# A change to a kernel

A Trainium2 kernel in raw Bass. Each change is traced through the code before it is run; then its result is given, and at the end why.

## The inputs

From the reference program:

~~~python
D_MODEL = 1024
BATCH = 1
SEQ = 1024
DEPTH = 1
ATT_HEADS = 8
ATT_HEAD_DIM = 64
ATT_WIDTH = ATT_HEADS * ATT_HEAD_DIM
Q_BLOCK = 128
FORGET_BIAS_CENTER = 2.0
GM_GROUPS = 4
GM_GROUP_DIM = 128
GM_WIDTH = GM_GROUPS * GM_GROUP_DIM
GM_CHUNK = 128
PEER_HEADS = 8
PEER_KEY_DIM = 256
PEER_HALF = PEER_KEY_DIM // 2
N_KEYS = 128
N_EXPERTS = N_KEYS * N_KEYS
PEER_TOPK = 16
PEER_TOK_BLOCK = 128
IN_COLS = 3 * ATT_WIDTH + ATT_HEADS + 2 * GM_WIDTH + 2 * D_MODEL
SPLIT_POINTS = (ATT_WIDTH, 2 * ATT_WIDTH, 3 * ATT_WIDTH, 3 * ATT_WIDTH + ATT_HEADS,
                3 * ATT_WIDTH + ATT_HEADS + 2 * GM_WIDTH,
                3 * ATT_WIDTH + ATT_HEADS + 2 * GM_WIDTH + D_MODEL)
EPS = 1e-6
kernel_name = "fox_gmlp_peer_adaln_hybrid"
_drawn_inputs = setup_inputs
def setup_inputs(seed: int = 0) -> dict:
    key = jax.random.key(seed)
    ks = jax.random.split(key, 20)
    nrm = jax.random.normal
    L, D = DEPTH, D_MODEL
    return {
        "x": nrm(ks[0], (BATCH, SEQ, D), jnp.float32),
        "c": nrm(ks[1], (BATCH, D), jnp.float32),
        "w_mod": nrm(ks[2], (L, D, 6 * D), jnp.float32) * (0.5 * D ** -0.5),
        "b_mod": nrm(ks[3], (L, 6 * D), jnp.float32) * 0.02,
        "norm1_g": 1.0 + 0.05 * nrm(ks[4], (L, D), jnp.float32),
        "w_in": nrm(ks[5], (L, D, IN_COLS), jnp.float32) * D ** -0.5,
        "b_forget": FORGET_BIAS_CENTER + 0.5 * nrm(ks[6], (L, ATT_HEADS), jnp.float32),
        "ln_v_g": 1.0 + 0.05 * nrm(ks[7], (L, GM_WIDTH), jnp.float32),
        "w_spatial": nrm(ks[8], (L, GM_GROUPS, GM_CHUNK, GM_CHUNK), jnp.float32) * GM_CHUNK ** -0.5,
        "b_spatial": 1.0 + 0.1 * nrm(ks[9], (L, GM_GROUPS, GM_CHUNK), jnp.float32),
        "w_branch_a": nrm(ks[10], (L, ATT_WIDTH, D), jnp.float32) * ATT_WIDTH ** -0.5,
        "w_branch_b": nrm(ks[11], (L, GM_WIDTH, D), jnp.float32) * GM_WIDTH ** -0.5,
        "w_out": nrm(ks[12], (L, D, D), jnp.float32) * D ** -0.5,
        "norm2_g": 1.0 + 0.05 * nrm(ks[13], (L, D), jnp.float32),
        "w_query": nrm(ks[14], (L, D, PEER_HEADS * PEER_KEY_DIM), jnp.float32) * D ** -0.5,
        "sub_keys": nrm(ks[15], (L, PEER_HEADS, 2, N_KEYS, PEER_HALF), jnp.float32) * PEER_HALF ** -0.5,
        "expert_u": nrm(ks[16], (L, N_EXPERTS, D), jnp.float32) * D ** -0.5,
        "expert_v": nrm(ks[17], (L, N_EXPERTS, D), jnp.float32) * PEER_HEADS ** -0.5,
        "final_g": 1.0 + 0.05 * nrm(ks[18], (D,), jnp.float32),
    }
def setup_inputs(seed=0):
    import zlib
    import numpy as np
    out = dict(_drawn_inputs(seed))
    spreads = {}
    factors = {'b_mod': 3.358,
     'norm1_g': 4.522,
     'b_forget': 2.716,
     'ln_v_g': 8.0,
     'b_spatial': 4.318,
     'norm2_g': 14.066}
    for name, (base, spread) in spreads.items():
        noise = np.random.default_rng([zlib.crc32(name.encode()), seed]).standard_normal(out[name].shape)
        drawn = base * np.exp(spread * noise) if base else spread * noise
        out[name] = __import__('jax').numpy.asarray(drawn.astype(out[name].dtype))
    for name, factor in factors.items():
        out[name] = (out[name] * factor).astype(out[name].dtype)
    return out
~~~

## The kernel

This version passes the check below. Parts that the changes do not touch are left out, as marked.

~~~python
from contextlib import ExitStack
import concourse.bass as bass
from concourse import mybir
F32 = mybir.dt.float32
F32R = mybir.dt.float32r
BF16 = mybir.dt.bfloat16
F16 = mybir.dt.float16
U32 = mybir.dt.uint32
ALU = mybir.AluOpType
ACT = mybir.ActivationFunctionType
AX = mybir.AxisListType
P = 128
D = 1024
SEQ = 1024
KD = D // P
TT = SEQ // P
HALF = 512
NH, DH = 8, 64
AW = NH * DH
GG, GD = 4, 128
GW = GG * GD
PH, TOPK, NKEYS = 8, 16, 128
# ... lines 23 to 30 left out
GATHERED = 3
DENSE = SEQ - GATHERED * P
HD = DENSE // 2
# ... lines 34 to 37 left out
RETRIEVE = "retrieve"
# ... lines 39 to 45 left out
        self.bank = [self.psum[:, n, :] for n in range(8)]
    def sem(self, name, lasting=False):
        stack, sems = {False: (self.early, self.early_sems), RETRIEVE: (self.second, self.second_sems)}.get(lasting, (None, None))
        s = (stack or self.ctx).enter_context(self.nc.semaphore(name))
        if stack:
            sems.append(s)
        return s
# ... lines 53 to 68 left out
    def at(self, name, kb, shape, dt=F32):
        return self.nc.alloc_sbuf_tensor_at(name, shape, dt, offset=BASE + int(kb * KB))
# ... lines 71 to 80 left out
        self.hi = core.at(name + "_hi", kb_hi, shape, F32R)
        self.lo = core.at(name + "_lo", kb_lo, shape, F32R)
class Part:
    def __init__(self, halves, at):
        self.hi, self.lo = halves.hi[:, at], halves.lo[:, at]
# ... lines 86 to 88 left out
    def __init__(self, core, tag, raw, hi, lo, cw=CW, free=4, lasting=False):
# ... lines 90 to 97 left out
        self.loaded = core.sems(f"{tag}_loaded", 2, lasting)
        self.hi_done = core.sems(f"{tag}_hi_done", 2, lasting)
        self.lo_done = core.sems(f"{tag}_lo_done", 2, lasting)
        self.products = core.sem(f"{tag}_products", lasting)
        self.evicted = core.sem(f"{tag}_evicted", lasting)
    def load(self, sp, s, i, parts, ahead=False):
# ... lines 104 to 106 left out
        for k, src in parts:
# ... lines 108 to 121 left out
    def produced(self, unit):
        return unit + 1 + self.FREE + 1
    def channels_unit(self, nc, pe, bank, s, nb, x, half, unit, kbs=range(KD), xk=0):
# ... lines 125 to 156 left out
        self.ss_done, self.ms_done, self.root_done, self.rstd_done, self.turned, self.affine, self.halved = (
            core.sem(f"{tag}_{n}") for n in ("ss_done", "ms_done", "root_done", "rstd_done", "turned", "affine", "halved"))
# ... lines 159 to 166 left out
        at = slice(half * TT // 2, (half + 1) * TT // 2)
        nc.scalar.activation(self.root[:, at], self.ss[:, at], ACT.Sqrt).then_inc(self.root_done, 1)
    def invert(self, nc, dve, half):
        at = slice(half * TT // 2, (half + 1) * TT // 2)
# ... lines 171 to 188 left out
        self.nc, self.core, self.t, self.ring, self.w_query, self.sub_keys_t, self.h = nc, core, t, ring, w_query, sub_keys_t, h
# ... lines 190 to 212 left out
    U = 8
    NC = D // CW
    def __init__(self, nc, core, t, x, w_a, w_b, w_out, y, yb_hi, yb_lo, m, h2, x2_dram, begin):
        self.nc, self.core, self.t, self.begin = nc, core, t, begin
# ... lines 217 to 224 left out
        self.gate = [core.at(f"mg_gate{b}", 184 + 8 * b, [P, 2, SEQ]) for b in range(2)]
# ... lines 226 to 234 left out
        self.loaded, self.hi_done, self.lo_done = core.sems("mg_loaded", 2), core.sem("mg_hi_done"), core.sem("mg_lo_done")
        self.products, self.evicted = core.sem("mg_products"), core.sem("mg_evicted")
# ... lines 237 to 243 left out
        self.x2_done, self.squared, self.averaged, self.rooted, self.xn_done, self.turned, self.affine, self.halved = (
            core.sem(f"ro_{n}") for n in ("x2_done", "squared", "averaged", "rooted", "xn_done", "turned", "affine", "halved"))
# ... lines 246 to 270 left out
        at = self.out_columns(c) * CW
# ... lines 272 to 385 left out
        c, b, half, side = self.units[n]
        to, k = slice(half * HALF, (half + 1) * HALF), 2 * half
# ... lines 388 to 453 left out
        c, b, half, side = self.units[n]
# ... lines 455 to 464 left out
        ops = [(a[:, k0 + k, b * P:(b + 1) * P], v[k]) for a, v in ((w.lo, hi), (w.hi, lo), (w.hi, hi)) for k in range(4)]
# ... lines 466 to 482 left out
        def turn(tile):
            pe.wait_ge(self.xn_done, tile + 1)
            if tile >= 2:
                pe.wait_ge(self.affine, tile - 1)
            for k in range(KD):
                last = nc.tensor.transpose(self.core.bank[4 + 2 * (tile % 2) + k // 4][:, (k % 4) * P:(k % 4 + 1) * P],
                                           self.xn[tile % 2][:, k * P:(k + 1) * P], self.t.ident[:])
            last.then_inc(self.turned, 1)
# ... lines 491 to 524 left out
def front(nc, core, t, x, c_in, small, b_forget, norm, ring, ring_g, w_in, w_mod_first, w_mod_rest, w_spatial, b_spatial,
          h, u_t, gv, v, yb_hi, yb_lo, y, middle, retrieve_ahead):
    staged = [core.at(f"pj_staged{k}", 160 + 2 * k, [P, HALF]) for k in range(4)]
    WM = 3
# ... lines 529 to 540 left out
    FIRST = 4
# ... lines 542 to 549 left out
    stored, qk_hi = core.sems("pj_stored", 4, True), core.sem("pj_qk_hi")
    ws_in, bs_in, wm_in = core.sem("gm_ws_in"), core.sem("gm_bs_in"), core.sems("gm_wm_in", FIRST)
    turned, var_done, root_done, wt_done, vn_done, mixed, read = (
        core.sem(f"gm_{n}") for n in ("turned", "var_done", "root_done", "wt_done", "vn_done", "mixed", "read"))
# ... lines 554 to 587 left out
    AHEAD_GATES = 2
    def place(u):
        return u // TT, u // TT % 2, TT - 1 - u % TT
# ... lines 591 to 600 left out
        half = 1 - n // 4
# ... lines 602 to 605 left out
    with nc.Block() as block:
# ... lines 607 to 706 left out
        def _(dve):
# ... lines 708 to 762 left out
            def mod_tile(m):
                for b in (2 * m, 2 * m + 1):
# ... lines 765 to 767 left out
                    else:
                        src, row = wm[(b - FIRST) % WM], silu_rest
# ... lines 770 to 946 left out
        def _(pe):
# ... lines 948 to 950 left out
            def turn(n):
                k, half = norm_units[n]
                norm.scaled(pe, half)
                if n >= 3:
                    pe.wait_ge(norm.affine, n - 2)
                for tt in range(4):
                    last = nc.tensor.transpose(core.bank[4 + n % 3][:, tt * P:(tt + 1) * P],
                                               norm.xn[:, half * 4 + tt, k * P:(k + 1) * P], t.ident[:])
                last.then_inc(norm.turned, 1)
# ... lines 960 to 1012 left out
            def gate_ops(g):
                n, half = g // 2, g % 2
                ops = [(w[:, kb, :], hh[:, kb, half * HALF:(half + 1) * HALF])
                       for w, hh in passes(ring_g.halves[n % 2], h) for kb in range(KD)]
                return [(g, m, len(ops), lhsT, rhs) for m, (lhsT, rhs) in enumerate(ops)]
            def gate(pe, ops):
# ... lines 1019 to 1058 left out
            def weigh(m, r):
# ... lines 1060 to 1066 left out
                base = m % 2 * 2 * P
# ... lines 1068 to 1087 left out
            for m in range(PAIRS):
# ... lines 1089 to 1091 left out
                if m + AHEAD_GATES < 2 * GATE_SLOTS:
                    fill, ops = gate, gate_ops(m + AHEAD_GATES)
                else:
                    k = 2 * (m + AHEAD_GATES - 2 * GATE_SLOTS)
                    fill, ops = middle.merge, middle.merge_ops(k) + middle.merge_ops(k + 1)
# ... lines 1097 to 1118 left out
        def _(act):
# ... lines 1120 to 1134 left out
            def affine(n):
# ... lines 1136 to 1138 left out
                src = core.bank[4 + n % 3][:]
# ... lines 1140 to 1167 left out
            for n, (kind, col, c, per) in enumerate(slots):
# ... lines 1169 to 1173 left out
                for j in range(per):
# ... lines 1175 to 1195 left out
                    else:
                        use = 4 * c + j
                        wait(act, stored[use % 2], 16 * (use // 2))
# ... lines 1199 to 1213 left out
            def evict_gate(r):
                act.wait_ge(ring_g.products, ring_g.produced(r))
                act.wait_ge(stored[r % 2], 16 * (QK_USES + r // 2))
# ... lines 1217 to 1230 left out
            def raise_v(hd):
                if hd == 0:
                    act.wait_ge(ring.lo_done[LAST % 2], LAST // 2 + 2)
                elif hd == 1:
                    act.wait_ge(v_split, 2)
                    for j in (2, 3):
                        act.wait_ge(stored[j], 16 * QK_USES)
# ... lines 1238 to 1293 left out
        def _(pool):
            nc.gpsimd.memset(t.ident[:], 0.0).then_inc(idsem, 1)
            nc.gpsimd.memset(t.mask[:], 0.0).then_inc(idsem, 1)
            nc.gpsimd.memset(t.tri[:], 1.0).then_inc(idsem, 1)
            nc.gpsimd.iota(t.iota16[:], pattern=[[1, TOPK]], base=0, channel_multiplier=0,
                           allow_small_or_imprecise_dtypes=True)
            pool.wait_ge(idsem, 3)
            nc.gpsimd.affine_select(out=t.ident[:], in_=t.ident[:], compare_op=ALU.not_equal, fill=1.0, base=0,
                                    pattern=[[-1, P]], channel_multiplier=1).then_inc(consts, 1)
            nc.gpsimd.affine_select(out=t.mask[:], in_=t.mask[:], compare_op=ALU.is_ge, fill=NEG, base=0,
                                    pattern=[[-1, P]], channel_multiplier=1).then_inc(consts, 1)
            nc.gpsimd.affine_select(out=t.tri[:], in_=t.tri[:], compare_op=ALU.is_ge, fill=0.0, base=0,
                                    pattern=[[1, P]], channel_multiplier=-1).then_inc(consts, 1)
            for use in range(2 * QK_USES):
                c, j = use // 4, use % 4
                rows_at = slice(c * CW + (j % 2) * P, c * CW + (j % 2 + 1) * P)
                pool.wait_ge(qk_hi, use + 1)
                pool.dma_start(t.qk_dram[0, rows_at, (j // 2) * HALF:(j // 2 + 1) * HALF], staged_r[use % 2][:].bitcast(F32)).then_inc(stored[use % 2], 16)
                pool.wait_ge(ring.evicted, first[QK + c] + j + 1 + ring.FREE)
                pool.dma_start(t.qk_dram[1, rows_at, (j // 2) * HALF:(j // 2 + 1) * HALF],
                               staged_r[2 + use % 2][:].bitcast(F32)).then_inc(stored[2 + use % 2], 16)
            for r in range(2 * GATE_SLOTS):
                pool.wait_ge(ring_g.evicted, r + 1 + ring_g.FREE)
                pool.dma_start(t.gate_dram[(r // 2) * P:(r // 2 + 1) * P, (r % 2) * HALF:(r % 2 + 1) * HALF],
# ... lines 1318 to 1327 stand in the diff
        self.u_columns = expert_u_t
        self.u_rows = expert_u[0].rearrange("(i j) d -> j i d", j=NKEYS)
        self.dram = core.dram("ahead_dram", [self.BLOCKS, P, 2, HD])
        self.un_in, self.stored = core.sems("ah_un_in", 2, True), core.sems("ah_stored", 2, True)
        self.turned, self.hi_out, self.left, self.lo_out, self.hidden, self.gelued = (
            core.sem(f"ah_{n}", True) for n in ("turned", "hi_out", "left", "lo_out", "hidden", "gelued"))
# ... lines 1334 to 1373 stand in the diff
    def lower_columns(self, eng, unit_of, n):
        m = self.place(n)
        eng.wait_ge(self.raised, n + 1)
        unit_of.tensor_tensor(self.ut_lo[m], self.un[m][:], self.ut_hi[m].bitcast(F32), ALU.subtract).then_inc(self.lowered, 1)
    def load(self, sp, n, m):
# ... lines 1379 to 1393 stand in the diff
                kb = 4 * q + k
                last = self.nc.tensor.matmul(self.turn_bank[q][:, k * P:(k + 1) * P], self.un[m][:, kb * P:(kb + 1) * P], self.t.ident[:],
                                             start=k == 0, stop=k == 3, is_transpose=True, skip_group_check=True)
            last.then_inc(self.turned, 1)
    def leave(self, pe, n, m):
        for q in range(2):
            pe.wait_ge(self.hi_out, (n - self.HEADS) * 2 + (q + 1))
            self.nc.tensor.matmul(self.turn_bank[q].rearrange("p (k n) -> p k n", k=4), self.t.minus[:], self.ut(self.ut_hi, m, q),
                                  start=False, stop=True, skip_group_check=True).then_inc(self.left, 1)
    def hide(self, pe, n, m, half):
        if n < self.HEADS:
            pe.wait_ge(self.lowered, n + 1)
# ... lines 1406 to 1416 stand in the diff
            act.wait_ge(self.turned, (n - self.HEADS) * 2 + (q + 5))
            act.wait_ge(self.hidden, n * 2 + 2)
            self.nc.scalar.activation(self.ut(self.ut_hi, m, q), self.turn_bank[q].rearrange("p (k n) -> p k n", k=4),
                                      ACT.Copy).then_inc(self.hi_out, 1)
    def lower(self, act, n, m):
        for q in range(2):
            act.wait_ge(self.left, (n - self.HEADS) * 2 + (q + 1))
            self.nc.scalar.activation(self.ut(self.ut_lo, m, q), self.turn_bank[q].rearrange("p (k n) -> p k n", k=4),
                                      ACT.Copy).then_inc(self.lo_out, 1)
    def gelu(self, act, n, half, first=False):
        act.wait_ge(self.hidden, n * 2 + (half + 5))
# ... lines 1428 to 1433 stand in the diff
    def prime_scalar(self, act):
        act.sem_inc(self.lo_out, 2)
        act.sem_inc(self.gelued, 2)
def retrieve(block, nc, core, t, ring, begin, w_query, h, pick_i, pick_j, gate, ahead):
# ... lines 1438 to 1443 left out
    hots = core.at("rt_hots", 64, [P, 2 * TT * TOPK, TOPK], BF16)[:]
    hot = [hots[:, p * TT * TOPK:(p + 1) * TT * TOPK, :] for p in range(2)]
# ... lines 1446 to 1453 stand in the diff
    lowest, spare = core.at("rt_lowest", 202.5, [P, TT]), core.at("rt_spare", 202.75, [P, 8])
    placed, apart, hot_done, picked = (core.sem(f"rt_{n}", lasting=RETRIEVE) for n in ("placed", "apart", "hot_done", "picked"))
# ... lines 1456 to 1462 left out
    settled = core.sem("rt_settled", lasting=RETRIEVE)
    U = 4
    JOBS, FIRST_JOB = ahead.IN_HEADS, ahead.FIRST
    @block.sync
    def _(sp):
# ... lines 1468 to 1474 left out
        query_weights(5)
        for n in range(ahead.HEADS):
# ... lines 1477 to 1500 stand in the diff
        ring.split_lo(nc.gpsimd, pool, 1, 0, U)
        def decode(h, s):
            pl, (a, b) = place[:].rearrange("p t k -> p (t k)"), (ab[s][:, 0, :], ab[s][:, 1, :])
# ... lines 1504 to 1521 left out
            pool.drain()
            nc.gpsimd.tensor_scalar(b, b, 0.0, None, ALU.max)
# ... lines 1524 to 1543 stand in the diff
                                        ALU.mult).then_inc(picked, 1)
        ring.split_lo(nc.gpsimd, pool, 0, 1, 2 * U)
# ... lines 1546 to 1554 stand in the diff
        def units(d, half, j):
            ring.channels_unit(nc, pe, core.bank[j % 2], d % 2, j % 2, h, half, d * U + j)
        def scores(h, half):
            if h in (0, begin.FIRST_KEYS // 2) and half == 0:
                pe.wait_ge(sk_in[0 if h == 0 else 1], 16)
            pe.wait_ge(q_copied, h * U + 2 * half + 2)
            for m in range(2 * half, 2 * half + 2):
                pe.wait_ge(sc_copied, 4 + h * U + m - 1)
# ... lines 1563 to 1567 left out
        for d in range(PH):
            n = d - FIRST_JOB
            job = 0 <= n < JOBS
# ... lines 1571 to 1579 left out
            if job:
                ahead.hide(pe, n, n % 2, 1)
            scores(d, 1)
# ... lines 1583 to 1589 stand in the diff
        def exponentials(h):
            act.wait_ge(ranked, h + 1)
            nc.scalar.activation(lowest[:], best[:, :, 0], ACT.Copy, scale=-1.0)
            act.drain()
            for tt in range(TT):
                ins = nc.scalar.activation(gate[:, tt, h * TOPK:(h + 1) * TOPK], best[:, tt, :], ACT.Exp,
                                           bias=lowest[:, tt:tt + 1], accum_out=esum[:, tt, h:h + 1])
            ins.then_inc(exped, 1)
        def apart_squared(h, p):
            act.wait_ge(apart, h * 2 + (p + 1))
            nc.scalar.activation(hot[p], hot[p], ACT.Square)
            act.drain()
        def one_hot_side(h, p):
            nc.scalar.activation(hot[p], hot[p], ACT.Relu, scale=-1.0, bias=1.0).then_inc(hot_done, 1)
# ... lines 1604 to 1607 left out
        def queries(d, j):
            act.wait_ge(ring.products, ring.produced(d * U + j))
# ... lines 1610 to 1612 left out
        def score(d, half):
            if d >= 2 and half == 0:
                act.wait_ge(searched, d - 1)
            for m in range(2 * half, 2 * half + 2):
                act.wait_ge(scored, d * U + m + 1)
                nc.scalar.activation(sc[d % 2][:, 2 * m:2 * m + 2, :, :].rearrange("p t q k -> p (t q k)"), core.bank[4 + m % 2],
                                     ACT.Copy).then_inc(sc_copied, 1)
        def chunk(d, exps=None):
            n = d - FIRST_JOB
            job = 0 <= n < JOBS
            if 0 < d < PH - 1:
                ring.split_hi(nc, act, (d + 1) % 2, (d + 1) // 2, d * U)
            queries(d, 0)
# ... lines 1626 to 1643 stand in the diff
        chunk(1)
# ... lines 1645 to 1671 stand in the diff
            for r in range(len(values)):
                nc.vector.max(top[r][:, 0:8], values[r])
# ... lines 1674 to 1763 left out
        def normalise():
            dve.wait_ge(exped, PH)
# ... lines 1766 to 1781 left out
        dve.drain().then_inc(settled, 1)
        normalise()
        dve.drain().then_inc(settled, 1)
    return settled
class Scatter:
    G = 16
    def __init__(self, nc, core, t, ahead):
        self.nc, self.core, self.t, self.ahead = nc, core, t, ahead
        G, B = self.G, t.WB
        self.NG, self.GROUPS, self.TILES = B // G, DENSE // G, DENSE // B
        self.JOBS = ahead.BLOCKS - ahead.HEADS
# ... lines 1793 to 1799 stand in the diff
            for k, n in enumerate(("hj", "hi", "hg", "hl")))
        self.hot_g = [hot_g0, hot_g1]
        self.w = [core.at(f"sc_w{s}", 64 - 64 * s, [P, NKEYS, B]) for s in range(2)]
# ... lines 1803 to 1844 stand in the diff
            for g in range(GATHERED):
                nc.scalar.activation(g_gate[:, :, g], gate[:, TT - GATHERED + g, :], ACT.Copy)
        @block.vector
        def _(dve):
            for g in range(GATHERED):
                tile = TT - GATHERED + g
                last = nc.vector.scalar_tensor_tensor(out=g_row[:, :, g], in0=pick_i[:, tile, :], scalar=float(NKEYS),
# ... lines 1852 to 1859 stand in the diff
    def vector(self, dve, then):
        nc = self.nc
        keys = self.iota[:].unsqueeze(1).to_broadcast([P, self.G // 2, NKEYS, 2])
        for g in range(self.GROUPS):
            s = g % 2
# ... lines 1865 to 1871 stand in the diff
                dve.wait_ge(self.laid, 2)
            nc.vector.tensor_tensor(self.hot_i[s][:], keys, self.pairs(self.it, g), ALU.is_equal)
            if g == 0:
                dve.wait_ge(self.rounded, 1)
# ... lines 1876 to 1881 left out
    def tensor(self, pe, then):
        nc, ahead = self.nc, self.ahead
        ahead.leave(pe, *self.job(0))
        for g in range(self.GROUPS):
            pe.wait_ge(self.hot_dve, g + 1)
            for q in range(self.G // 4):
                if g >= 1:
                    pe.wait_ge(self.evicted, 4 * (g - 1) + q + 1)
                for tt in range(4):
                    pair, one = (q * 4 + tt) // 2, tt % 2
# ... lines 1892 to 1897 left out
            if k < self.JOBS and g % 3 < 2:
                ahead.hide(pe, *self.job(k), g % 3)
# ... lines 1900 to 1906 stand in the diff
    def scalar(self, act, then, between):
        ahead = self.ahead
        for g in range(self.GROUPS):
            tile = g // self.NG
            s = tile % 2
            if g % self.NG == 0 and tile >= 2:
                act.wait_ge(self.stored[s], tile // 2 * 16)
# ... lines 1914 to 1929 left out
    def store(self, eng, tile, first=0, end=NKEYS // 2, done=None):
        eng.dma_start(self.t.w_dram[first:end, :, tile:tile + 1, :].rearrange("c j b n -> j c (b n)"),
                      self.w[tile % 2][:, 2 * first:2 * end, :].rearrange("p (c e) t -> p c (e t)", e=2)).then_inc(
                          done or self.stored[tile % 2], 16)
    def stored_first(self, eng):
        eng.wait_ge(self.stored[0], (self.TILES + 1) // 2 * 16)
        eng.wait_ge(self.stored[1], (self.TILES // 2 - 1) * 16)
        eng.wait_ge(self.first_stored, 16)
    def sync(self, sp, then):
        ahead = self.ahead
        sp.wait_ge(self.turned, 2)
        sp.wait_ge(self.based, 1)
# ... lines 1942 to 1953 left out
    def stored_all(self, eng):
        for s in range(2):
            eng.wait_ge(self.stored[s], self.TILES // 2 * 16)
        eng.wait_ge(self.rows_stored, 16)
def experts(block, nc, core, t, expert_u, expert_u_t, expert_v, h, h_rows, acc, g_row, g_gate, ahead, scatter, end):
# ... lines 1959 to 1966 left out
    ROWS = 2 * GATHERED
    SLOTS = 2 * ROWS
    un = core.at("ex_un", 188, [P, 2, KD, P])
# ... lines 1970 to 1979 left out
    first_out = [[core.at(f"ex_first{j}{n}", kb + 1.25 * n, [P, HD]) for n in range(4)] for j, kb in enumerate((180, 172))]
    FIRST_TURN = scatter.GROUPS - scatter.NG
    FIRST_PARTS = ((1, 2), (3, 4), (5, 6, 7), (8, 9), (10, 11), (12, 13), (14, 15, 16), (17, 18), (19, 20), (21, 22), (23, 24, 25), (26, 27))
# ... lines 1983 to 1990 stand in the diff
    h_rows_in = core.sem("ex_h_rows_in")
    u_row_in, v_row_in = core.sems("ex_u_row_in", 3), core.sems("ex_v_row_in", 3)
    u_hi, u_lo, v_hi, v_lo, hidden, gelued, weighed, c_hi, c_lo, summed, added = (
        core.sem(f"ex_{n}") for n in ("u_hi", "u_lo", "v_hi", "v_lo", "hidden", "gelued", "weighed", "c_hi", "c_lo",
                                      "summed", "added"))
    row_used, dot_gelued, pre_in, cleared, indexed, carried = (
        core.sem(f"ex_{n}") for n in ("row_used", "dot_gelued", "pre_in", "cleared", "indexed", "carried"))
# ... lines 1998 to 2029 left out
    def rows_in(c, k):
        return c * 32 + 16 * (k // 3 + 1)
# ... lines 2032 to 2035 left out
    def load_u(sp, i, j, first=False):
# ... lines 2037 to 2039 left out
        sp.dma_start(un[:, 0:n].rearrange("p e k x -> p (e k x)"),
                     expert_u_t[bass.ds(c, 1), :, 0:n, :].rearrange("c p e f -> p (c e f)")).then_inc(un_in, 16)
# ... lines 2042 to 2049 left out
    def load_pre(sp, i, second=False):
        sp.wait_ge(c_lo, i * (4 * PERIOD) + ((16 if second else 8) + PRIME))
        n = i + (ahead.EVERY - LATE) if second else i
        for half in range(2):
# ... lines 2054 to 2061 left out
    def _(sp):
# ... lines 2063 to 2080 left out
        for half in range(2):
            sp.wait_ge(ahead.stored[half], ahead.BLOCKS * 16)
        scatter.stored_all(sp)
        def step(i, j):
# ... lines 2085 to 2094 left out
        sp.wait_ge(hidden, ALL_HIDDEN)
# ... lines 2096 to 2099 left out
    def _(pool):
        u_all, v_all = expert_u[0], expert_v[0]
        def gather(all_rows, to, s, col, done):
            nc.gpsimd.indirect_dma_start(to[:], None, all_rows, bass.IndirectOffsetOnAxis(row[s][:, col:col + 1], 0)).then_inc(done, 16)
        def refill(c, s, slot, all_rows, to, col, done):
            pool.wait_ge(row_used, c * SLOTS + slot)
            if slot == 1:
                pool.wait_ge(indexed, c + 2)
            pool.sem_inc(carried, 1)
            gather(all_rows, to[col % 3], s, col, done[col % 3])
        def rows(c, s, last=False):
            for k in range(3):
                refill(c, s, 2 * k + 1, u_all, u_row, 3 + k, u_row_in)
                refill(c, s, 2 * k + 2, v_all, v_row, k, v_row_in)
            for k in range(3):
                if not last:
                    refill(c, s, 2 * k + 7, u_all, u_row, ROWS + k, u_row_in)
                refill(c, s, 2 * k + 8, v_all, v_row, 3 + k, v_row_in)
        pool.wait_ge(scatter.copied, 4 * (scatter.GROUPS - 1))
        pool.wait_ge(indexed, 1)
        pool.sem_inc(carried, 1)
        for k in range(3):
            gather(u_all, u_row[k], 2, k, u_row_in[k])
        pool.wait_ge(scatter.copied, 4 * scatter.GROUPS)
        with pool.Fori(0, NSTEP // 2 - 1) as i:
            for s in range(2):
                rows(i * 2 + s, s)
        rows(NSTEP - 2, 0)
        rows(NSTEP - 1, 1, last=True)
        end.gpsimd(pool)
    @block.tensor
    def _(pe):
# ... lines 2132 to 2134 left out
        def hide(n, bank):
            e, half = n // 2, n % 2
            ops = [(ut(a, e, k), b[:, k, half * HD:(half + 1) * HD])
                   for a, b in ((h.lo, h.hi), (h.hi, h.lo), (h.hi, h.hi)) for k in range(KD)]
            for m, (lhsT, rhs) in enumerate(ops):
                last = nc.tensor.matmul(core.bank[bank][:, 0:HD], lhsT, rhs, start=m == 0, stop=m == len(ops) - 1)
            last.then_inc(hidden, 1)
        def share(s, odd, tt, out, kept, v):
            ops = [(a[s if e < 2 else odd][e % 2][:, tt * P:(tt + 1) * P], b(e))
# ... lines 2144 to 2159 left out
        def step(i, j, held, hiding=True, v=in_turn, odd=1):
# ... lines 2161 to 2174 left out
            banks = share_banks(j, units(j + 2) if hiding else 4)
# ... lines 2176 to 2208 left out
    def _(act):
# ... lines 2210 to 2239 left out
        def upper_block(i, j, e, last=False):
# ... lines 2241 to 2246 left out
        def gelu(i, j, banks):
            for n in range(4):
                if n < units(j):
                    act.wait_ge(hidden, before(i, j, n + 1 + PRIME))
                    if n < 2:
                        act.wait_ge(c_lo, i * (4 * PERIOD) + (4 * j + (n - 1 if j % 2 else n - 3) + PRIME))
                    elif j % 2 == 0:
                        act.wait_ge(c_lo, i * (4 * PERIOD) + (4 * j + n - 1 + PRIME))
                    nc.scalar.activation(x(j, n)[:], core.bank[banks[n]][:, 0:HD], ACT.Gelu_apprx_tanh).then_inc(gelued, 1)
                if j % 2 == 0 and n % 2:
                    upper_block(i, j, n // 2)
# ... lines 2258 to 2267 left out
        def prepare_rows(r, half, s, n=2 * ROWS):
# ... lines 2269 to 2271 left out
        def step(i, j, splitting=False, hides=None, parts=None):
# ... lines 2273 to 2303 left out
        for half in range(2):
# ... lines 2305 to 2333 left out
        for half in range(2):
# ... lines 2335 to 2340 left out
    def _(dve):
# ... lines 2342 to 2373 left out
        def lower_block(i, j, e, last=False):
# ... lines 2375 to 2400 left out
        def pair(c, k, first=False):
# ... lines 2402 to 2406 left out
        def shares(i, j, banks, splitting=0, part=None, first=False):
# ... lines 2408 to 2477 left out
        def step(i, j, parts=None, first=False):
# ... lines 2479 to 2508 left out
        def add(j, n):
            to = acc[:, KEPT + n, j % 2 * HALF:(j % 2 + 1) * HALF]
            dve.wait_ge(summed, (NI * PERIOD + j) * NU + (n + 1 + PRIME))
            banks = share_banks(1, units(3)) if j == 1 else share_banks(j)
# ... lines 2513 to 2528 left out
        self.nc, self.core, self.t, self.final_g, self.acc, self.out = nc, core, t, final_g, acc, out
        self.xs = core.at("fi_xs", 40, [P, 2, HALF])
        self.products = [core.at(f"fi_product{k}", 148 + 2 * k, [P, HALF]) for k in range(2)]
# ... lines 2532 to 2539 left out
        self.summed, self.rooted, self.normed, self.stored = (core.sem(f"fi_{n}") for n in ("summed", "rooted", "normed", "stored"))
# ... lines 2541 to 2589 left out
        whole, half = slice(0, D), (slice(0, HALF), slice(HALF, D))
# ... lines 2591 to 2645 left out
        core = Core(nc, ctx)
# ... lines 2647 to 2661 left out
        ring = WeightRing(core, "pj", (112, 120), (128, 136), (144, 152))
# ... lines 2663 to 2682 left out
        pick_i, pick_j, gate = (core.at(f"pick{k}", 184 + 4 * k, [P, TT, P]) for k in range(3))
        ahead = Ahead(nc, core, t, expert_u, expert_u_t, h2)
# ... lines 2685 to 2712 left out
    turned = np.asarray(inputs["w_mod"])[0].T.reshape(6, KD, P, D)
# ... lines 2714 to 2723 left out
~~~

## The check

Each version is built for the chip and then run in the instruction-level simulator with its race detector on. The run must end, and the outputs must be finite and agree with the reference within bounds. A version can fail by a data race, a semaphore race, a deadlock, NaN or inf, wrong values, a read of memory that it has not written, or a refusal by the build. The simulator fills memory that was never written with NaN and refuses most reads of bytes that still belong to an earlier tile. The race detector takes semaphore waits and drains, with what follows from them, as order. Queue order serves between TensorE's matmuls and transposes, except in the row-tile case below; on another engine it does not order a compute instruction's write after an earlier compute instruction's read, whatever the distance. It also counts as data races, when nothing orders them, two engines on one PSUM bank and 32-partition quadrant, reads included; two matmuls from different row tiles of one tiling mode into one bank and quadrant; and two Pool instructions in which different Q7 cores both read or both write the same 16 partitions, the cores being counted from each operand's start partition. A wait on an engine's compute instruction covers its earlier compute instructions. Most reads of SBUF or PSUM bytes last written under another tensor's name are refused, padding included.

## Change 1, to the kernel above

~~~diff
--- before.py
+++ after.py
@@ -1318,10 +1318,10 @@
                                staged[r % 2][:]).then_inc(stored[r % 2], 16)
             middle.gpsimd(pool)
 class Ahead:
-    FIRST, IN_HEADS, IN_TAIL = 2, 6, 6
+    FIRST, IN_HEADS, IN_TAIL = 2, 6, 7
     HEADS = IN_HEADS + IN_TAIL
     EVERY = NKEYS // 8
-    EXTRA = 8
+    EXTRA = 9
     BLOCKS = EVERY + EXTRA
     def __init__(self, nc, core, t, expert_u, expert_u_t, h):
         self.nc, self.core, self.t, self.h = nc, core, t, h
@@ -1334,40 +1334,51 @@
         self.raised, self.lowered = core.sem("ah_raised", RETRIEVE), core.sem("ah_lowered", RETRIEVE)
     def place_heads(self):
         at = self.core.at
-        self.un = [at(f"ah_un_rt{m}", (136, 140, 160, 164)[m], [P, KD, P]) for m in range(4)]
+        self.un = [at(f"ah_un_rt{m}", kb, [P, KD, P]) for m, kb in enumerate((136, 140, 160, 164, 8, 24, 72))]
         self.g = [at(f"ah_g_rt{m}", kb, [P, HD]) for m, kb in enumerate((22.5, 196))]
-        self.ut_hi, self.ut_lo = ([at(f"ah_{n}{m}", kb + 4 * m, [P, KD, P], F32R)[:] for m in range(2)] + [
-            hh[:, :, DENSE + m * P:DENSE + (m + 1) * P] for m in range(2)] for n, kb, hh in (("hi", 88, self.h.hi), ("lo", 136, self.h.lo)))
+        self.ut_hi, self.ut_lo = ([at(f"ah_{n}{m}", kb, [P, KD, P], F32R)[:] for m, kb in enumerate(places)] for n, places in (
+            ("hi", (88, 92, 168, 172, 12, 28, 76)), ("lo", (136, 140, 160, 164, 8, 24, 72))))
         self.hide_bank = (self.core.bank[7], self.core.bank[2])
+        self.last = (self.ut_lo[6], self.ut_hi[6], self.hide_bank[1], self.g[1])
         self.un_first = at("ah_un_first", 180, [P, D])
+        self.iota = at("sc_iota", 199.5, [P, NKEYS, 2], F16)
     def place_scatter(self):
         at = self.core.at
         self.un = [self.un_first, at("ah_un_sc", 184, [P, D])]
-        self.g = [at(f"ah_g_sc{m}", 197 + 1.25 * m, [P, HD]) for m in range(2)]
+        self.g = [at(f"ah_g_sc{m}", kb, [P, HD]) for m, kb in enumerate((197.25, 196))]
         self.ut_hi, self.ut_lo = ([hh[:, :, DENSE + m * P:DENSE + (m + 1) * P] for m in range(2)] for hh in (self.h.hi, self.h.lo))
         self.turn_bank, self.hide_bank = self.core.bank[0:2], self.core.bank[2:4]
     def ut(self, ut, m, q):
         return ut[m][:, 4 * q:4 * q + 4, :]
     def block(self, n):
         return n * 8 + 7 if n < self.EVERY else (n - self.EXTRA) * 8 + 3
-    TAIL_PLACES = (0, 2, 1, 3, 0, 1)
+    TAIL_PLACES = (0, 2, 3, 4, 1, 5, 6)
     def place(self, n):
         return self.TAIL_PLACES[n - self.IN_HEADS] if n >= self.IN_HEADS else n % 2
     def before(self, n):
         return max(k for k in range(-2, n) if self.place(k) == self.place(n))
     def wait_place(self, eng, n):
         eng.wait_ge(self.hidden, self.before(n) * 2 + 6)
+    TAIL_LOADS = (1, 2, 3, 0, 4, 5, 6)
+    def columns_in(self, n):
+        if n < self.IN_HEADS:
+            return self.un_in[n % 2], n // 2 * 16 + 16
+        turn = self.IN_HEADS + self.TAIL_LOADS.index(n - self.IN_HEADS)
+        return self.un_in[turn % 2], turn // 2 * 16 + 16
+    def rows_in(self, k):
+        return self.un_in[k % 2], ((self.HEADS + 1 - k % 2) // 2 + k // 2) * 16 + 16
     def load_columns(self, sp, n):
         m = self.place(n)
+        loaded, count = self.columns_in(n)
         if m < 2:
             self.wait_place(sp, n)
         if n >= self.IN_HEADS:
-            sp.wait_ge(self.un_in[n % 2], n // 2 * 16)
+            sp.wait_ge(loaded, count - 16)
         step, e = divmod(self.block(n), 2)
-        sp.dma_start(self.un[m][:].rearrange("p k x -> p (k x)"), self.u_columns[step, :, e, :]).then_inc(self.un_in[n % 2], 16)
+        sp.dma_start(self.un[m][:].rearrange("p k x -> p (k x)"), self.u_columns[step, :, e, :]).then_inc(loaded, 16)
     def raise_columns(self, act, n):
         m = self.place(n)
-        act.wait_ge(self.un_in[n % 2], n // 2 * 16 + 16)
+        act.wait_ge(*self.columns_in(n))
         if m < 2:
             self.wait_place(act, n)
         self.nc.scalar.activation(self.ut_hi[m], self.un[m][:], ACT.Copy).then_inc(self.raised, 1)
@@ -1379,15 +1390,14 @@
         sp.wait_ge(self.turned, (n - self.HEADS) * 2 + 2)
         sp.dma_start(self.un[m][:], self.u_rows[:, bass.ds(self.block(n), 1), :].rearrange("j a d -> j (a d)")).then_inc(self.un_in[m], 16)
     def load_first(self, sp):
-        m = self.HEADS % 2
-        sp.wait_ge(self.hidden, (self.HEADS - 2) * 2 + 6)
-        sp.wait_ge(self.un_in[m], self.HEADS // 2 * 16)
-        sp.dma_start(self.un_first[:], self.u_rows[:, self.block(self.HEADS), :]).then_inc(self.un_in[m], 16)
+        loaded, count = self.rows_in(0)
+        sp.wait_ge(loaded, count - 16)
+        sp.dma_start(self.un_first[:], self.u_rows[:, self.block(self.HEADS), :]).then_inc(loaded, 16)
     def store(self, sp, n, half):
         sp.wait_ge(self.gelued, n * 2 + (half + 3))
         sp.dma_start(self.dram[bass.ds(n, 1), :, half, :].rearrange("a e t -> e (a t)"), self.g[half][:]).then_inc(self.stored[half], 16)
-    def turn(self, pe, n, m, pair):
-        pe.wait_ge(self.un_in[m], pair * 16 + 16)
+    def turn(self, pe, n, m):
+        pe.wait_ge(*self.rows_in(n - self.HEADS))
         for q in range(2):
             pe.wait_ge(self.lo_out, (n - self.HEADS) * 2 + (q + 1))
             for k in range(4):
@@ -1406,11 +1416,12 @@
         else:
             pe.wait_ge(self.lo_out, (n - self.HEADS) * 2 + 4)
         pe.wait_ge(self.gelued, n * 2 + (half + 1))
+        self.multiply(pe, self.ut_lo[m], self.ut_hi[m], self.hide_bank[half], half)
+    def multiply(self, pe, lo, hi, bank, half):
         to = slice(half * HD, (half + 1) * HD)
-        ops = [(a[:, k, :], b[:, k, to]) for a, b in ((self.ut_lo[m], self.h.hi), (self.ut_hi[m], self.h.lo), (self.ut_hi[m], self.h.hi))
-               for k in range(KD)]
+        ops = [(a[:, k, :], b[:, k, to]) for a, b in ((lo, self.h.hi), (hi, self.h.lo), (hi, self.h.hi)) for k in range(KD)]
         for i, (lhsT, rhs) in enumerate(ops):
-            last = self.nc.tensor.matmul(self.hide_bank[half][:, 0:HD], lhsT, rhs, start=i == 0, stop=i == len(ops) - 1)
+            last = self.nc.tensor.matmul(bank[:, 0:HD], lhsT, rhs, start=i == 0, stop=i == len(ops) - 1)
         last.then_inc(self.hidden, 1)
     def upper(self, act, n, m):
         for q in range(2):
@@ -1428,6 +1439,15 @@
         if not first:
             act.wait_ge(self.stored[half], n * 16)
         self.nc.scalar.activation(self.g[half][:], self.hide_bank[half][:, 0:HD], ACT.Gelu_apprx_tanh).then_inc(self.gelued, 1)
+    def hide_last(self, pe):
+        pe.wait_ge(self.gelued, self.HEADS * 2)
+        lo, hi, bank, _ = self.last
+        self.multiply(pe, lo, hi, bank, 1)
+    def gelu_last(self, act):
+        act.wait_ge(self.hidden, self.HEADS * 2 + 4)
+        act.wait_ge(self.stored[1], (self.HEADS - 1) * 16)
+        _, _, bank, g = self.last
+        self.nc.scalar.activation(g[:], bank[:, 0:HD], ACT.Gelu_apprx_tanh).then_inc(self.gelued, 1)
     def prime_tensor(self, pe):
         pe.sem_inc(self.turned, 4)
         pe.sem_inc(self.hidden, 4)
@@ -1446,8 +1466,8 @@
     top = (core.at("rt_top", 197.25, [P, TT, TOPK])[:], core.bank[6][:, 0:TT * TOPK].rearrange("p (t k) -> p t k", k=TOPK))
     top_f = [core.at(f"rt_top_f{s}", (198, 19)[s], [P, TT, 2, TOPK]) for s in range(2)]
     top_i = [x[:].bitcast(U32) for x in top_f]
-    best, place = core.at("rt_best", 199, [P, TT, TOPK]), core.at("rt_place", 199.5, [P, TT, TOPK], U32)
-    shifted_place = core.at("rt_shifted_place", 200, [P, TT * TOPK], U32)
+    best, place = core.at("rt_best", 199, [P, TT, TOPK]), core.at("rt_place", 200, [P, TT, TOPK], U32)
+    shifted_place = core.at("rt_shifted_place", 85.5, [P, TT * TOPK], U32)
     ab = [core.at(f"rt_ab{s}", (201, 20)[s], [P, 2, TT * TOPK]) for s in range(2)]
     place_f, eighth, less = (core.at(f"rt_part{k}", 21 + k / 2, [P, TT * TOPK]) for k in range(3))
     esum, einv = core.at("rt_esum", 202, [P, TT, PH]), core.at("rt_einv", 202.25, [P, TT * PH])
@@ -1477,24 +1497,25 @@
             if n + 2 < JOBS:
                 ahead.load_columns(sp, n + 2)
             if n == JOBS - 2:
+                sp.wait_ge(ring.lo_done[0], PH // 2 + 1)
+                sp.wait_ge(ring.products, ring.produced((PH - 1) * U - 1))
+                ahead.load_columns(sp, JOBS + 1)
+                ahead.load_columns(sp, JOBS + 2)
+                sp.wait_ge(ring.hi_done[1], PH // 2 + 1)
+                sp.wait_ge(ring.lo_done[1], PH // 2 + 1)
+                ahead.load_columns(sp, JOBS + 3)
                 ahead.load_columns(sp, JOBS)
-                sp.wait_ge(ring.hi_done[0], PH // 2 + 1)
-                sp.wait_ge(ring.lo_done[0], PH // 2 + 1)
-                ahead.load_columns(sp, JOBS + 1)
+            ahead.store(sp, n, 0)
             if n == JOBS - 1:
-                ahead.load_columns(sp, JOBS + 2)
-                ahead.load_columns(sp, JOBS + 3)
-            if JOBS <= n < JOBS + 3 and n != JOBS + 1:
-                ahead.load_columns(sp, JOBS + (4 if n == JOBS else 5))
-            for half in range(2):
-                ahead.store(sp, n, half)
+                sp.wait_ge(ring.products, ring.produced(PH * U - 1))
+                ahead.load_columns(sp, JOBS + 4)
+                ahead.load_columns(sp, JOBS + 5)
+                ahead.load_columns(sp, JOBS + 6)
+            ahead.store(sp, n, 1)
             if n + 6 < PH:
                 query_weights(n + 6)
-            if n == ahead.HEADS - 2:
-                sp.wait_ge(ring.products, ring.produced((PH - 1) * U - 1))
+            if n == JOBS:
                 ahead.load_first(sp)
-        for half in range(2):
-            sp.wait_ge(ahead.stored[half], ahead.HEADS * 16)
     @block.gpsimd
     def _(pool):
         pool.sem_inc(ring.lo_done[1], 1)
@@ -1524,20 +1545,15 @@
             pool.drain()
             if h >= 1:
                 pool.wait_ge(concluded, h)
-            if h == PH - 2:
-                ahead.lower_columns(pool, nc.gpsimd, JOBS + 1)
-                ahead.lower_columns(pool, nc.gpsimd, JOBS + 2)
             for p in range(2):
                 nc.gpsimd.tensor_tensor(hot[p], ab[s][:, p, :].unsqueeze(2).to_broadcast([P, TT * TOPK, TOPK]),
                                         t.iota16[:].unsqueeze(1).to_broadcast([P, TT * TOPK, TOPK]),
                                         ALU.subtract).then_inc(apart, 1)
             if h + 3 < PH:
                 ring.split_lo(nc.gpsimd, pool, (h + 3) % 2, (h + 3) // 2, (h + 3) * U)
-            if h < PH - 2:
-                ahead.lower_columns(pool, nc.gpsimd, h + 1)
+            for n in range(h + 1, h + (4 if h == PH - 3 else 2)) if h < PH - 2 else (JOBS + 3,):
+                ahead.lower_columns(pool, nc.gpsimd, n)
             for p in range(2):
-                if h == PH - 2:
-                    ahead.lower_columns(pool, nc.gpsimd, JOBS + 3 + p)
                 hot4 = hot[p].rearrange("p (t k) a -> p t k a", t=TT)
                 pool.wait_ge(hot_done, h * 2 + (p + 1))
                 nc.gpsimd.tensor_tensor(hot4, hot4, top_f[s][:, :, p, :].unsqueeze(2).to_broadcast([P, TT, TOPK, TOPK]),
@@ -1546,9 +1562,13 @@
         ahead.lower_columns(pool, nc.gpsimd, 0)
         for d in range(PH - 1):
             decode(d, d % 2)
+            if d == 0:
+                nc.gpsimd.iota(ahead.iota[:], pattern=[[1, NKEYS], [0, 2]], base=0, channel_multiplier=0,
+                               allow_small_or_imprecise_dtypes=True)
             if d == 1:
                 core.clear_early(pool)
-        ahead.lower_columns(pool, nc.gpsimd, JOBS + 5)
+        for n in range(JOBS + 4, JOBS + 7):
+            ahead.lower_columns(pool, nc.gpsimd, n)
     @block.tensor
     def _(pe):
         ahead.prime_tensor(pe)
@@ -1583,7 +1603,8 @@
         for k in range(ahead.IN_TAIL):
             n = JOBS + k
             for half in range(2):
-                ahead.hide(pe, n, ahead.place(n), half)
+                if (k, half) != (ahead.IN_TAIL - 1, 1):
+                    ahead.hide(pe, n, ahead.place(n), half)
     @block.scalar
     def _(act):
         ahead.prime_scalar(act)
@@ -1626,18 +1647,21 @@
             if 0 <= n + 1 <= JOBS:
                 ahead.raise_columns(act, n + 1)
             queries(d, 1)
+            if d == PH - 1:
+                ahead.raise_columns(act, JOBS + 1)
+                ahead.raise_columns(act, JOBS + 2)
             score(d, 0)
             if d == 0:
                 ring.split_hi(nc, act, 1, 0, 0)
             if exps is not None:
                 one_hot(exps)
             queries(d, 2)
+            if d == PH - 1:
+                ahead.gelu(act, n, 0)
             queries(d, 3)
             score(d, 1)
-            if d == PH - 1:
-                ahead.raise_columns(act, JOBS + 1)
             if job:
-                for half in range(2):
+                for half in range(1 if d == PH - 1 else 0, 2):
                     ahead.gelu(act, n, half, first=n == 0)
         chunk(0)
         nc.scalar.activation(t.minus[:], t.ident[:], ACT.Copy, scale=-1.0)
@@ -1645,27 +1669,29 @@
         for h in range(PH - 2):
             exponentials(h)
             chunk(h + 2, h)
-        ahead.raise_columns(act, JOBS + 2)
+        ahead.raise_columns(act, JOBS + 3)
         ahead.gelu(act, JOBS, 0)
+        exponentials(PH - 2)
         ahead.gelu(act, JOBS, 1)
-        ahead.raise_columns(act, JOBS + 3)
-        exponentials(PH - 2)
+        apart_squared(PH - 2, 0)
         ahead.gelu(act, JOBS + 1, 0)
-        apart_squared(PH - 2, 0)
+        one_hot_side(PH - 2, 0)
+        apart_squared(PH - 2, 1)
         ahead.gelu(act, JOBS + 1, 1)
-        one_hot_side(PH - 2, 0)
+        one_hot_side(PH - 2, 1)
         ahead.gelu(act, JOBS + 2, 0)
-        apart_squared(PH - 2, 1)
+        ahead.raise_columns(act, JOBS + 4)
+        ahead.raise_columns(act, JOBS + 5)
         ahead.gelu(act, JOBS + 2, 1)
-        ahead.raise_columns(act, JOBS + 4)
-        one_hot_side(PH - 2, 1)
+        ahead.raise_columns(act, JOBS + 6)
         ahead.gelu(act, JOBS + 3, 0)
-        ahead.raise_columns(act, JOBS + 5)
         ahead.gelu(act, JOBS + 3, 1)
+        ahead.gelu(act, JOBS + 4, 0)
         exponentials(PH - 1)
-        for k in (4, 5):
-            for half in range(2):
-                ahead.gelu(act, JOBS + k, half)
+        ahead.gelu(act, JOBS + 4, 1)
+        ahead.gelu(act, JOBS + 5, 0)
+        ahead.gelu(act, JOBS + 5, 1)
+        ahead.gelu(act, JOBS + 6, 0)
     @block.vector
     def _(dve):
         def top16(values, rest, top, top_i, then=None):
@@ -1793,7 +1819,7 @@
         assert 3 * self.JOBS <= self.GROUPS
         self.it, self.jt = core.at("sc_it", 172, [P, SEQ], F16), core.at("sc_jt", 174, [P, SEQ], F16)
         self.gp = [core.at(f"sc_g{k}", 176 + 2 * k, [P, SEQ], F16) for k in range(2)]
-        self.iota = core.at("sc_iota", 196, [P, NKEYS, 2], F16)
+        self.iota = ahead.iota
         places = [*range(140, 172, 4)]
         self.hot_j, self.hot_i, hot_g0, hot_g1 = (
             [core.at(f"sc_{n}{s}", places[4 * s + k], [P, G // 2, NKEYS, 2], F16) for s in range(2)]
@@ -1803,42 +1829,40 @@
         self.copied, self.hot_dve, self.evicted = (core.sem(f"sc_{n}") for n in ("copied", "hot_dve", "evicted"))
         self.stored, self.first_stored = core.sems("sc_stored", 2), core.sem("sc_first_stored")
         self.rows_stored = core.sem("sc_rows_stored")
-        self.turned, self.iota_done, self.rounded, self.laid, self.based = (
-            core.sem(f"sc_{n}") for n in ("turned", "iota_done", "rounded", "laid", "based"))
+        self.turned, self.rounded, self.laid, self.based = (
+            core.sem(f"sc_{n}") for n in ("turned", "rounded", "laid", "based"))
         self.FIRST_STEPS, self.ROW_STEPS = 4, (TT - GATHERED) * D // (2 * B)
     GATE_SCALE = 2.0 ** 15
     def prepare(self, block, pick_i, pick_j, gate, g_row, g_gate, settled):
         nc, core, t, ahead = self.nc, self.core, self.t, self.ahead
         core_turned = self.turned
-        banks = {"j": 2, "i": 6, "gate": 4}
+        banks = {"j": 4, "i": 6, "gate": 4}
         def left(of):
             return core.psum[:, banks[of]:banks[of] + 2, :].rearrange("p b n -> p (b n)")
         self.left = left("gate")
-        @block.gpsimd
-        def _(pool):
-            pool.wait_ge(ahead.stored[1], ahead.HEADS * 16)
-            nc.gpsimd.iota(self.iota[:], pattern=[[1, NKEYS], [0, 2]], base=0, channel_multiplier=0,
-                           allow_small_or_imprecise_dtypes=True).then_inc(self.iota_done, 1)
         @block.tensor
         def _(pe):
-            n, m = self.job(0)
-            ahead.turn(pe, n, m, n // 2)
-            pe.wait_ge(ahead.gelued, 2 * ahead.HEADS + 2)
-            for of, src in (("j", pick_j), ("i", pick_i), ("gate", gate)):
-                if of == "gate":
-                    pe.wait_ge(settled, 2)
-                else:
-                    pe.wait_ge(settled, 1)
+            ahead.turn(pe, *self.job(0))
+            def turn_picks(of, src):
                 for half in range(2):
                     for k in range(4):
                         last = nc.tensor.transpose(core.bank[banks[of] + half][:, k * P:(k + 1) * P], src[:, half * 4 + k, :], t.ident[:])
                 last.then_inc(core_turned, 1)
+            pe.wait_ge(settled, 1)
+            turn_picks("j", pick_j)
+            pe.wait_ge(ahead.gelued, 2 * ahead.HEADS + 1)
+            turn_picks("i", pick_i)
+            ahead.hide_last(pe)
+            pe.wait_ge(settled, 2)
+            pe.wait_ge(self.laid, 1)
+            turn_picks("gate", gate)
         @block.scalar
         def _(act):
             ahead.upper(act, *self.job(0))
             for a, (of, dst) in enumerate((("j", self.jt), ("i", self.it))):
                 act.wait_ge(core_turned, a + 1)
                 nc.scalar.activation(dst[:], left(of), ACT.Copy).then_inc(self.laid, 1)
+            ahead.gelu_last(act)
             act.wait_ge(core_turned, 3)
             nc.scalar.activation(self.gp[0][:], left("gate"), ACT.Copy, scale=self.GATE_SCALE).then_inc(self.rounded, 1)
             ahead.lower(act, *self.job(0))
@@ -1852,8 +1876,7 @@
                                                       in1=pick_j[:, tile, :], op0=ALU.mult, op1=ALU.add)
             last.then_inc(self.based, 1)
     def job(self, k):
-        n = self.ahead.HEADS + k
-        return n, n % 2
+        return self.ahead.HEADS + k, k % 2
     def pairs(self, v, g):
         return v[:, g * self.G:(g + 1) * self.G].rearrange("p (a b) -> p a b", b=2).unsqueeze(2).to_broadcast(
             [P, self.G // 2, NKEYS, 2])
@@ -1865,7 +1888,6 @@
             if g >= 2:
                 dve.wait_ge(self.copied, 4 * (g - 1))
             else:
-                dve.wait_ge(self.iota_done, 1)
                 dve.wait_ge(self.laid, 1)
             nc.vector.tensor_tensor(self.hot_j[s][:], keys, self.pairs(self.jt, g), ALU.is_equal)
             if g == 0:
@@ -1900,7 +1922,7 @@
             if k + 1 < self.JOBS and g % 3 >= 1:
                 n, m = self.job(k + 1)
                 if g % 3 == 1:
-                    ahead.turn(pe, n, m, n // 2)
+                    ahead.turn(pe, n, m)
                 else:
                     ahead.leave(pe, n, m)
             then(g)
@@ -1983,8 +2005,8 @@
     PEELED = len(FIRST_PARTS) // PERIOD
     u_row = [core.at(f"ex_u_row{k}", 140 + 4 * k, [P, D]) for k in range(3)]
     v_row = [core.at(f"ex_v_row{k}", 152 + 4 * k, [P, D]) for k in range(3)]
-    row = [core.at(f"ex_row{s}", 199.5 + s / 16, [P, 2 * ROWS], U32) for s in range(3)]
-    dot, act_dot, coef = (core.at(f"ex_{n}", 199.6875 + k / 16, [P, ROWS]) for k, n in enumerate(("dot", "act_dot", "coef")))
+    row = [core.at(f"ex_row{s}", 198.5 + s / 16, [P, 2 * ROWS], U32) for s in range(3)]
+    dot, act_dot, coef = (core.at(f"ex_{n}", 198.6875 + k / 16, [P, ROWS]) for k, n in enumerate(("dot", "act_dot", "coef")))
     v_rows = expert_v[0].rearrange("(i j) d -> j i d", j=NKEYS)
     gates = g_gate[:].rearrange("p n g -> p (n g)")
     un_in, vn_in, w_in = core.sem("ex_un_in"), core.sem("ex_vn_in"), core.sems("ex_w_in", 2)
~~~

### Trace

1. Hunks in order.
- `Ahead` constants: HEADS 12 to 13, EXTRA 8 to 9, BLOCKS 24 to 25.
- `place_heads`: seven places instead of four, `self.last`, and `sc_iota` at 199.5. `place_scatter`: `g` moves to 197.25 and 196.
- `columns_in`/`rows_in`: new `un_in` counts; `load_first` and `turn` use them.
- `multiply`, `hide_last`, `gelu_last`: half 1 of head 12 moves into `prepare`.
- `rt_place` to 200, `rt_shifted_place` to 85.5.
- SP, Pool, PE and ACT retrieve loops: loads, lowers, raises and gelus reordered; the closing `stored` waits are removed.
- `prepare`: pick j goes to banks 4 and 5; the Pool iota block and `iota_done` are removed. `job` gives k % 2.
- `ex_row`, `ex_dot` and the rest move down 1 KiB.

2. Do the block counts agree? `Scatter.JOBS` = 25-13 = 12, as 24-12 was, and 36 <= 640/16 = 40 holds. `block(16)` = (16-9)*8+3 = 59 and `block(24)` = 123. `load_pre` reads n = i + (EVERY - LATE), so the match needs LATE = 6. LATE and the expert loop bounds are in lines left out; the index form is consistent with LATE derived from EXTRA, but that is not shown.

3. `un_in` counts. Heads 0..5 give each semaphore 48. SP issues +1, +2, +3, +0 at n = 4 and +4, +5, +6 at n = 5, which is exactly `TAIL_LOADS`. Turns 6, 8, 10, 12 take `un_in[0]` to 64, 80, 96, 112; turns 7, 9, 11 take `un_in[1]` to 64, 80, 96. Each load first waits count-16, so two DMAs never share a count in flight. `rows_in(0)` = ((14)//2)*16+16 = 128, after 112. `rows_in(1)` = 6*16+16 = 112, after 96. `rows_in(2)` = 144. With 13 heads the parity is handled, and `job` k % 2 picks `un_first` for k = 0.

4. Are the new places free when loaded? Each place is 4 KiB of un/lo plus 4 KiB of hi: 160/168, 164/172, 8/12, 24/28, 72/76. The retrieve ring's addresses are left out, but the waits group cleanly. 160..168 waits `lo_done[0]`, and 168..176 also has chunk 6's products, `produced(27)`. 8..16 waits `hi_done[1]` and `lo_done[1]` at 5. 24..32 and 72..80 wait `produced(31)`. The dropped `hi_done[0]` wait leaves `lo_done[0]`; a split's low part subtracts the high part, so it should follow it, though `split_lo` is not printed. `rt_hots` ends at 64+8 = 72, clear of place 6. ACT's writes to hi follow the load through `act.wait_ge(*self.columns_in(n))`.

5. Reused places. Head 6 takes place 0: `before` = 4, wait 14 = 4+2*5, so heads 0..4 are done. Head 10 takes place 1: `before` = 5, wait 16. Both close for SP and ACT in `wait_place`.

6. Could the reordering deadlock? In chunk 7 ACT raises 6 and then 7 and 8. These need SP's loads, which need chunk 7's split: `split_hi` in chunk 6 and `split_lo(7)` in `decode(4)`, before its lower of head 5. Those do not need ACT in chunk 7. Pool in `decode(5)` lowers 6, 7, 8 after both `apart` increments, so ACT's `one_hot(5)`, which follows the raises, is not held. `decode(6)` lowers 9 after `raise_columns(JOBS + 3)`, the first tail instruction on ACT. Lowers of 10..12 follow the hot sides of h = 6, and ACT issues those before gelu(8,0). gelu(10,0) needs lowered 11, reached after raise 10 and `decode(6)`. Raise and lower both run in head order, so counts n+1 mean what they say.

7. SP stores. `store(5,0)` waits gelued 13; ACT does gelu(5,0) after `queries(d, 2)`, and `hide(5,0)` needs only lowered 6. The last three loads wait all products and hidden 16, met by `hide(5,1)`. gelu(6,1) needs `store(5,1)`, issued after those loads; they need nothing from gelu(6,1). `load_first` waits 112 after n = 6, with all products already waited for, which is later than the old product wait.

8. The split last head. After `hide(12,0)` hidden = 4+24+1 = 29; `upper(13)` waits 28 and turned 5, 6, met by `turn` with `lo_out` primed to 2. It writes h columns 640..768, while `multiply` for half 1 reads 320..640. `hide_last` waits gelued 26, so bank 2's gelu(11,1) is past; `gelu_last` waits hidden 30 and `stored[1]` 192. SP's `store(12,1)` waits 28, which is 2 + 26, met by `gelu_last`.

9. Can scatter's first `hide(13,0)`, in bank 2, catch `gelu_last` reading bank 2? Its gelued wait is only 27. But it also waits `lo_out` 4, and ACT reaches `lower` after `gelu_last`; under the checker's rule the wait covers the earlier ACT instruction. Likewise gelu(13,1) into 196 waits `stored[1]` 208, that is, the store from `ah_g_rt1`. The removed closing waits are replaced here.

10. PSUM in `prepare`. Pick j in 4 and 5 follows `settled` 1, after DVE has used the scores. Pick i in 6 and 7 needs gelued 27, which is gelu(12,0) reading bank 7; `top` in bank 6 is behind `settled`. Gate overwrites 4 and 5 after `laid` 1, ACT's read of them. TensorE writes and ACT reads on the same bank are thus ordered, as the Trainium skill's PSUM page requires per bank and quadrant.

11. The iota. Who orders Pool's write before DVE's `is_equal`? It is issued after `decode(0)`, ahead of every later `picked` increment. DVE must take those results before `settled` (its waits are left out), so a `picked` wait for h >= 1 covers it. Bytes 199.5..200 are vacated by `rt_place` (now 200..200.5, below `ab` at 201) and by `ex_row`; nothing printed rewrites them. GpSimd writes SBUF only here, which is legal.

12. Small bytes. `ah_g_sc0` is 197.25..198.5; `ex_row` starts at 198.5 and the coefficients end below 198.875, under `best` at 199. Its overlap with `rt_top_f` (198..199) comes after the picks settle. `shifted_place` at 85.5..86 lies between place 6's end at 80 and hi at 88; its other occupants are in lines left out, so that is open.

13. Weighing. No printed line gives a fault. Open are the unseen LATE arithmetic with an odd EXTRA, and 85.5 KiB. The riskiest new access is the bank 2 hand-over between `gelu_last` and `hide(13,0)`, closed by `pe.wait_ge(self.lo_out, (n - self.HEADS) * 2 + 4)`. The forecast is a pass; a missed ordering would most likely show as a data race.

Verdict before the run: it passes the check (chance of passing: 75 in 100).

### Result

The version passed the check. It also gave the right result on a Trainium2 chip.

## Why change 1 passed

A near version failed with a data race:

~~~text
RaceCondition: Single-core race (core 0)
WRITE(ex_row2_12007) without proper synchronization with prior op READ(sc_iota_8079) which is DVE instruction #2110, but this WRITE is only synchronized with DVE instructions through #2106.
Prior Instruction I-19388 : DVE TensorTensor out=[dt.float16@sc_hi0_11850_set:[[2048, 128], [1, 2048]]] in=[dt.float16@sc_iota_8079_set:[[256, 128], [0, 8], [1, 256]], dt.float16@sc_it_11844_set+608:[[1024, 128], [2, 8], [0, 128], [1, 2]]] op=AluOpType.is_equal 
[cut]
~~~

From that version to this one:

~~~diff
--- before.py
+++ after.py
@@ -2006,6 +2006,6 @@
     u_row = [core.at(f"ex_u_row{k}", 140 + 4 * k, [P, D]) for k in range(3)]
     v_row = [core.at(f"ex_v_row{k}", 152 + 4 * k, [P, D]) for k in range(3)]
-    row = [core.at(f"ex_row{s}", 199.5 + s / 16, [P, 2 * ROWS], U32) for s in range(3)]
-    dot, act_dot, coef = (core.at(f"ex_{n}", 199.6875 + k / 16, [P, ROWS]) for k, n in enumerate(("dot", "act_dot", "coef")))
+    row = [core.at(f"ex_row{s}", 198.5 + s / 16, [P, 2 * ROWS], U32) for s in range(3)]
+    dot, act_dot, coef = (core.at(f"ex_{n}", 198.6875 + k / 16, [P, ROWS]) for k, n in enumerate(("dot", "act_dot", "coef")))
     v_rows = expert_v[0].rearrange("(i j) d -> j i d", j=NKEYS)
     gates = g_gate[:].rearrange("p n g -> p (n g)")
~~~

The easy break is the reuse of 199.5 KiB. The change moves the table to `self.iota = at("sc_iota", 199.5, [P, NKEYS, 2], F16)`: 128 × 2 × 2 bytes, so 199.5 to 200. The kernel before kept it at 196, away from `ex_row` at 199.5. After the move, the old row addresses would lie inside the table.

The near version left them there. Its message names DVE's `is_equal` reading `sc_iota` with `sc_it` at +608. That is 38 × 16, so group 38 of 0 to 39, against a write of `ex_row2`. The write was ordered with DVE only through #2106, and the read is #2110. The writing instruction is not printed; `ex_row2` is `row[2]`, which the first gathers read.

Here `row` starts at 198.5 and `coef` ends below 198.875, so no row byte touches the table and no order with DVE's group 38 is needed. The table, in turn, has its place because `rt_place` moved to 200. The new row place begins where `ah_g_sc0` ends: 197.25 + 1.25 = 198.5.

The rule is the stated check: its race detector takes waits and drains, with what follows from them, as order, and it found too few in the near version. The message supplies the pair.

The trace in hindsight. The forecast was right. Steps 11 and 12 hold the decisive addresses: 199.5 to 200 "vacated by `rt_place`" and "by `ex_row`", with the rows at 198.5. They do not say that scatter's late groups still read the table when a row is written, and step 13 ranks bank 2 as riskiest instead.

Step 3 is false as worded: "Each load first waits count-16". In `load_columns`, `if n >= self.IN_HEADS` gives that wait to heads 6 to 12 only; heads 0 to 5 wait on `hidden`. Step 7's "`hide(5,0)` needs only lowered 6" is also false as worded: `hide` waits for `gelued` at `n * 2 + (half + 1)` too, here 11, which gelu(4,0) meets, so the conclusion stands.

The other counts of steps 3 to 9 recheck. Steps 2, 4, 11 and 12 rested partly on left-out lines (LATE, ring addresses, DVE's `picked` waits, the `rt_top_f` overlap). The pass settles for the check the doubts on LATE and 85.5 KiB.

To carry over. When a buffer moves to a new SBUF address, list every tensor placed on those bytes, those of the phases before and after included, and check either that they are disjoint or that waits or drains, with what follows from them, order the later one's writes after the earlier one's last reads and writes.
